# A change to a kernel

A Trainium2 kernel in raw Bass. Each change is traced through the code before it is run; then its result is given, and at the end why.

## The inputs

From the reference program:

~~~python
D_MODEL = 1024
BATCH = 1
SEQ = 256
DEPTH = 1
D_MIX = D_MODEL
HGRN_WIDTH = (3 * D_MIX) // 4
HGRN_DK = 128
HGRN_HEADS = HGRN_WIDTH // HGRN_DK
HGRN_DV = HGRN_WIDTH // HGRN_HEADS
HGRN_CHUNK = 64
ATTN_WIDTH = D_MIX - HGRN_WIDTH
ATTN_HEAD_DIM = 64
ATTN_HEADS = ATTN_WIDTH // ATTN_HEAD_DIM
ROT_DIM = ATTN_HEAD_DIM // 4
ROPE_THETA = 500000.0
MOBA_BLOCK = 256
MOBA_TOPK = 3
Q_BLOCK = 128
N_EXPERTS = 32
TOP_K = 4
D_FF = D_MODEL
SWIGLU_ALPHA = 1.702
SWIGLU_LIMIT = 7.0
MOE_BLOCK = 256
N_MOD = 6
RMS_EPS = 1e-6
D_PROJ = 4 * HGRN_WIDTH + 3 * ATTN_WIDTH
kernel_name = "hymba_hgrn2_moba_moe_block"
_drawn_inputs = setup_inputs
def setup_inputs(seed: int = 0) -> dict:
    key = jax.random.key(seed)
    ks = jax.random.split(key, 20)
    f32 = jnp.float32
    nrm = lambda k, shape, s: jax.random.normal(k, shape, f32) * s
    x = jax.random.normal(ks[0], (BATCH, SEQ, D_MODEL), f32)
    c = jax.random.normal(ks[1], (BATCH, D_MODEL), f32)
    offset = jax.random.randint(ks[2], (BATCH, 1), 0, 4096, dtype=jnp.int32)
    positions = offset + jnp.arange(SEQ, dtype=jnp.int32)[None, :]
    return {
        "x": x,
        "c": c,
        "positions": positions,
        "w_ada": nrm(ks[3], (DEPTH, D_MODEL, N_MOD * D_MODEL), 0.5 * D_MODEL ** -0.5),
        "b_ada": nrm(ks[4], (DEPTH, N_MOD * D_MODEL), 0.02),
        "norm1_g": 1.0 + nrm(ks[5], (DEPTH, D_MODEL), 0.02),
        "w_in": nrm(ks[6], (DEPTH, D_MODEL, D_PROJ), D_MODEL ** -0.5),
        "hgrn_lb_logits": nrm(ks[7], (DEPTH + 1, HGRN_WIDTH), 0.5),
        "hgrn_norm_g": 1.0 + nrm(ks[8], (DEPTH, HGRN_DV), 0.02),
        "attn_norm_g": 1.0 + nrm(ks[9], (DEPTH, ATTN_HEAD_DIM), 0.02),
        "w_out": nrm(ks[10], (DEPTH, D_MIX, D_MODEL), D_MIX ** -0.5),
        "norm2_g": 1.0 + nrm(ks[11], (DEPTH, D_MODEL), 0.02),
        "w_router": nrm(ks[12], (DEPTH, D_MODEL, N_EXPERTS), D_MODEL ** -0.5),
        "b_router": nrm(ks[13], (DEPTH, N_EXPERTS), 0.01),
        "w_gate_up": nrm(ks[14], (DEPTH, N_EXPERTS, D_MODEL, 2 * D_FF), D_MODEL ** -0.5),
        "b_gate_up": nrm(ks[15], (DEPTH, N_EXPERTS, 2 * D_FF), 0.02),
        "w_down": nrm(ks[16], (DEPTH, N_EXPERTS, D_FF, D_MODEL), D_FF ** -0.5),
        "b_down": nrm(ks[17], (DEPTH, N_EXPERTS, D_MODEL), 0.02),
        "final_norm_g": 1.0 + nrm(ks[18], (D_MODEL,), 0.02),
    }
def setup_inputs(seed=0):
    import zlib
    import numpy as np
    out = dict(_drawn_inputs(seed))
    spreads = {}
    factors = {'norm1_g': 5.565,
     'hgrn_lb_logits': 3.691,
     'hgrn_norm_g': 7.068,
     'attn_norm_g': 40.224,
     'norm2_g': 16.255,
     'b_router': 29.782,
     'b_gate_up': 30.618,
     'b_down': 64.0,
     'final_norm_g': 8.311}
    for name, (base, spread) in spreads.items():
        noise = np.random.default_rng([zlib.crc32(name.encode()), seed]).standard_normal(out[name].shape)
        drawn = base * np.exp(spread * noise) if base else spread * noise
        out[name] = __import__('jax').numpy.asarray(drawn.astype(out[name].dtype))
    for name, factor in factors.items():
        out[name] = (out[name] * factor).astype(out[name].dtype)
    return out
~~~

## The kernel

This version passes the check below. Parts that the changes do not touch are left out, as marked.

~~~python
import math
from contextlib import ExitStack
import numpy as np
import concourse.bass as bass
from concourse import mybir
F32 = mybir.dt.float32
F32R = mybir.dt.float32r
I32 = mybir.dt.int32
U32 = mybir.dt.uint32
U8 = mybir.dt.uint8
ALU = mybir.AluOpType
ACT = mybir.ActivationFunctionType
AX = mybir.AxisListType
P = 128
D = 1024
T = 256
TT = T // P
KC = D // P
HEADS = 6
HW_ = HEADS * P
AH = 4
HD = 64
AW = AH * HD
ROT = HD // 4
HALF = ROT // 2
THETA = 500000.0
NE = 32
TOPK = 4
FF = D
CAP = 64
PASSES = T // CAP
EPS = 1e-6
ALPHA = 1.702
LIMIT = 7.0
U = 2048
SLOTS = 12
PRE = 4
GU_UNITS = 4
NU = 12
F32_UNIT = 10
SPLIT = [u for u in range(NU) if u != F32_UNIT]
BUFS = 3
BUF = {u: u % BUFS for u in SPLIT}
SG = {"a": slice(0, 4), "b": slice(2, 4)}
AT = {"a": slice(0, 4), "b": slice(4, 6)}
WIN_UNITS = 15
CG = 256
NEG = -1e30
MOD_BANKS = (6, 7, 0, 1, 2)
ROWS = 3 * KC + 2 * HEADS
def stream_plan():
    plan = [("ada1", k) for k in range(KC)]
    for j in range(WIN_UNITS):
        plan += [("win", j), ("ada2", j)]
    plan.append(("ada2", WIN_UNITS))
    plan += [("wout", j) for j in range(D // CG)]
    return plan
def decoder_block(nc, x, c, positions, w_ada, b_ada, norm1_g, w_in, lb_logits, hgrn_g, attn_g,
# ... lines 59 to 65 left out
    with ExitStack() as ctx:
        def sb(name, shape, dt=F32):
            return ctx.enter_context(nc.sbuf_tensor(name, shape, dt))
        def sem(name):
            return ctx.enter_context(nc.semaphore(name))
        ps = ctx.enter_context(nc.psum_tensor("ps", [P, 8 * 512], F32))
        def bank(b, n=1):
            return ps[:, b * 512:(b + n) * 512]
        ring = sb("ring", [P, SLOTS * U])
        whi = sb("whi", [P, BUFS, U], F32R)
        with nc.sbuf_tensor("ht", [P, KC, T], F32) as ht:
            pass
        wlo = sb("wlo", [P, BUFS, U], F32R)
        xg = sb("xg", [P, KC, 2, CAP], F32R)
        at = sb("at", [P, 6, 2, CAP], F32R)
        xs = sb("xs", [P, TT, D])
        hb = sb("hb", [P, TT, D])
        mod = sb("mod", [P, 4, D])
        yacc = sb("yacc", [P, TT, D])
        def slot(s):
            return ring[:, s * U:(s + 1) * U]
        arena_at = [PRE * U]
        def arena(n):
            a = arena_at[0]
            arena_at[0] += n
            assert arena_at[0] <= SLOTS * U
            return ring[:, a:a + n]
# ... lines 93 to 117 left out
        guT = sb("guT", [P, 8, CAP])
        sgz = sb("sgz", [P, 4, 2, CAP])
        pe_ = sb("pe_", [P, TT, CAP])
        gts = sb("gts", [P, T])
        bgu = sb("bgu", [P, NE, 16])
        posx = sb("posx", [P, TT, PASSES * NE + 1])
# ... lines 124 to 126 left out
        ident = sb("ident", [P, P])
# ... lines 128 to 130 left out
        iota_s = sb("iota_s", [P, TT, CAP])
# ... lines 132 to 134 left out
        count_i = sb("count_i", [P, 1], I32)
        sg = sgz[:, :, 0, :]
# ... lines 137 to 144 left out
        sums = small[:, 24:36]
# ... lines 146 to 161 left out
        outs = mod[:, 2, :]
        gate2 = mod[:, 3, :]
        gfin = hb[:, 1, :]
        ld = {n: sem("ld_" + n) for n in
              "x c pos rows ada2_bias bgu hg ag wr br g2 bdown gfin".split()}
        raw = [sem(f"raw{s}") for s in range(SLOTS)]
        sig = {n: sem("s_" + n) for n in
               """ident consts masks_iota csil colsT ada1 a1 lb_max lb_done bguT bgu_read ssq rsq rstd rs1
               h1 h1T h1T_act h1T_dve sin_arg sins rot aT aT_copied sc_even sc sc_read sc_ready expd pT pT_copied
               o_att o_att_read aatt_ms aatt_sq cross cross_copied oh oh_sq oh_ms oh_rs oh_read hg_read hg_cat
               oT oT_act oT_dve ada2 mod_copied g2_read acc0 x1 ssq2 rms2 rs2 h2 h2T h2T_act h2T_dve logits v8 e4 gates
               routed cum bd y_zero npass out_rms out_ssq out_rs fin stored ofin""".split()}
        win_sig = sem("win_sig")
        act_evac = sem("act_evac")
        ada1_dve = sem("ada1_dve")
# ... lines 177 to 189 left out
        hi_rdy = sem("hi_rdy")
        lo_rdy = sem("lo_rdy")
        used = sem("used")
        m = {n: sem("m_" + n) for n in
             """xg_hi xg ga p pg gt gt_cp gua_cp gub_cp ta tb bias_a bias_b g_a g_b sig_a sig_b
             a_a a_b ah_a ah_b al_a al_b cb0 cb1 y0 y1 out_cp u_a u_b t""".split()}
        def buffer_user(u):
            before = [v for v in SPLIT if v < u and BUF[v] == BUF[u]]
            return before[-1] + 1 + NU if before else max(v for v in SPLIT if BUF[v] == BUF[u]) + 1
# ... lines 199 to 202 left out
        def landed(eng, key):
            n = place[key]
            eng.wait_ge(raw[n % PRE], 16 * (n // PRE + 1))
        def used_by(eng, key):
            kind, j = key
            s = {"ada1": ada1_dve, "win": win_pe, "wout": wout_pe, "ada2": ada_dve}[kind]
            eng.wait_ge(s, j + 1)
# ... lines 210 to 214 left out
        def unit_src(kind, j):
            if kind == "ada1":
                return ada_v[0, :, j, 0:U]
            if kind == "ada2":
                return ada_v[0, :, j % KC, U * (1 + j // KC):U * (2 + j // KC)]
            if kind == "win":
                return win_v[0, :, :, win_col[j]:win_col[j] + CG]
            return wout_v[0, :, :, CG * j:CG * (j + 1)]
        def model_chunk(k):
            return slice(k // 2 * 2 * P + k % 2, (k // 2 + 1) * 2 * P, 2)
        def expert_load(sp, e, u):
            dst = slot(u)
            if u < 2 * GU_UNITS:
                half, k2 = u // GU_UNITS, u % GU_UNITS
                src = w_gate_up[0, e, k2 * 2 * P:(k2 + 1) * 2 * P, :]
                src = src.rearrange("(p k) (g n) -> p (k g) n", p=P, g=2)[:, :, half * 512:(half + 1) * 512]
                sp.dma_start(dst.rearrange("p (k n) -> p k n", k=4), src).then_inc(raw[u], 16)
            else:
                k2 = u - 2 * GU_UNITS
                src = w_down[0, e, k2 * 2 * P:(k2 + 1) * 2 * P, :].rearrange("(k p) n -> p k n", p=P)
                sp.dma_start(dst.rearrange("p (k n) -> p k n", k=2), src).then_inc(raw[u], 16)
# ... lines 236 to 288 left out
        def _(pool):
            own = [0]
            def link(ins):
                own[0] += 1
                ins.then_inc(pool_c, 1)
                pool.wait_ge(pool_c, own[0])
# ... lines 295 to 335 left out
                return
            pool.wait_ge(sig["g2_read"], 1)
            pool.memset(yacc[:, :, :], 0.0).then_inc(sig["y_zero"], 1)
            pool.wait_ge(sig["npass"], 1)
            turns = pool.value_load(count_i[0:1, 0:1], min_val=NE, max_val=NE * PASSES)
            with pool.Fori(0, turns) as i:
                e = pool.snap(i & (NE - 1))
# ... lines 343 to 348 left out
        def _(act):
            own = [0]
            def link(ins):
                own[0] += 1
                ins.then_inc(act_c, 1)
                act.wait_ge(act_c, own[0])
            A = nc.scalar.activation
# ... lines 356 to 392 left out
            def half_copy(name):
                act.wait_ge(sig[name], 1)
                nc.scalar.copy(ht[:, 0:KC // 2, :].rearrange("p k t -> p (k t)"), bank(4, 2)).then_inc(sig[name + "_act"], 1)
# ... lines 396 to 433 left out
            for j in range(8):
                act.wait_ge(sig["ada2"], j + 1)
                nc.scalar.copy(mod[:, j // 2, (j % 2) * 512:(j % 2 + 1) * 512], bank(MOD_BANKS[j % 5])).then_inc(sig["mod_copied"], 1)
            half_copy("oT")
            if debug:
                return
            act.wait_ge(sig["hg_cat"], TT)
            act.dma_start(yacc[:, 0, :], norm2_g.to_broadcast([P, D])).then_inc(ld["g2"], 16)
            for j in range(D // CG):
                act.wait_ge(sig["x1"], j + 1)
                if j:
                    act.wait_ge(sig["ssq2"], TT * j)
                for t in range(TT):
                    A(tmp2[:, t * CG:(t + 1) * CG], xs[:, t, j * CG:(j + 1) * CG], ACT.Square,
                      accum_out=ssq4[:, t, j:j + 1]).then_inc(sig["ssq2"], 1)
            act.dma_start(mod[0:NE, 0, :], b_down[0]).then_inc(ld["bdown"], 16)
            act.wait_ge(sig["rms2"], 1)
            A(rstd, rstd, ACT.Sqrt).then_inc(sig["rs2"], 1)
            half_copy("h2T")
            act.wait_ge(sig["v8"], 1)
            A(e4, e4, ACT.Exp).then_inc(sig["e4"], 1)
            act.wait_ge(m["ga"], 1)
            nc.scalar.copy(xg[:, :, 0, :], bank(5).rearrange("p (k s) -> p k s", k=KC)).then_inc(m["xg_hi"], 1)
            act.wait_ge(sig["bd"], 1)
            turns = act.value_load(count_i[0:1, 0:1], min_val=NE, max_val=NE * PASSES)
            def hi(i, u):
                act.wait_ge(raw[u], i * 16 + (raw_base[u] + 16))
                act.wait_ge(used, i * NU + buffer_user(u))
                nc.scalar.copy(whi[:, BUF[u], :], slot(u)).then_inc(hi_rdy, 1)
            def silu_part(i, s):
                act.wait_ge(m["g_" + s], i + 1)
                A(sg, guT[:, 0:4, :], ACT.Sigmoid, scale=ALPHA).then_inc(m["sig_" + s], 1)
            def act_hi(i, s):
                act.wait_ge(m["a_" + s], i + 1)
                nc.scalar.copy(at[:, AT[s], 0, :], sg[:, SG[s], :]).then_inc(m["ah_" + s], 1)
            def first_part(i):
                hi(i, 0)
                act.wait_ge(m["gt"], i + 1)
                nc.scalar.copy(gts[:, :], ps[:, 4 * 512:4 * 512 + T]).then_inc(m["gt_cp"], 1)
                hi(i, 1)
                act.wait_ge(used, i * NU + NU)
                nc.scalar.copy(outs, bank(6, 2)).then_inc(m["out_cp"], 1)
                for u in range(2, 6):
                    hi(i, u)
                act.wait_ge(used, i * NU + (NU + GU_UNITS))
                nc.scalar.copy(gu_a, bank(0, 2)).then_inc(m["gua_cp"], 1)
                for u in range(6, 9):
                    hi(i, u)
            def second_part(i):
                silu_part(i, "a")
                act_hi(i, "a")
                hi(i, 9)
                act.wait_ge(used, i * NU + (NU + 2 * GU_UNITS))
                nc.scalar.copy(gu_b, bank(2, 2)).then_inc(m["gub_cp"], 1)
                act.wait_ge(m["ga"], i + 2)
                nc.scalar.copy(xg[:, :, 0, :], bank(5).rearrange("p (k s) -> p k s", k=KC)).then_inc(m["xg_hi"], 1)
                hi(i, 11)
                silu_part(i, "b")
                act_hi(i, "b")
            first_part(0)
            with act.Fori(0, act.snap(turns - 1)) as i:
                second_part(i)
                first_part(act.snap(i + 1))
            second_part(act.snap(turns - 1))
            act.wait_ge(m["gt"], turns + 1)
            nc.scalar.copy(gts[:, :], ps[:, 4 * 512:4 * 512 + T]).then_inc(m["gt_cp"], 1)
            act.wait_ge(used, turns * NU + NU)
            nc.scalar.copy(outs, bank(6, 2)).then_inc(m["out_cp"], 1)
            act.dma_start(gfin, final_g.rearrange("(a d) -> a d", a=1).to_broadcast([P, D])).then_inc(ld["gfin"], 16)
            for n, t in enumerate((1, 0)):
                act.wait_ge(sig["ofin"], n + 1)
                A(hb[:, 0, :], xs[:, t, :], ACT.Square,
                  accum_out=ssq[:, t:t + 1]).then_inc(sig["out_ssq"], 1)
                act.wait_ge(sig["out_rms"], n + 1)
                A(rstd[:, t:t + 1], rstd[:, t:t + 1], ACT.Sqrt).then_inc(sig["out_rs"], 1)
        @block.tensor
        def _(pe):
            mm = nc.tensor.matmul
            def turn_all(src, name, ready):
                for t in range(TT):
                    pe.wait_ge(ready, t + 1)
                    for k in range(KC):
                        last = nc.tensor.transpose(ps[:, 2048 + k * T + t * P:2048 + k * T + (t + 1) * P],
                                                   src[:, t, k * P:(k + 1) * P], ident[:, :])
                last.then_inc(sig[name], 1)
# ... lines 519 to 547 left out
            def attention_turn():
                pe.wait_ge(sct_done, 2)
                pe.wait_ge(sig["rot"], 1)
                for ch in range(4):
                    for t in range(TT):
                        last = nc.tensor.transpose(ps[:, 3 * 512 + ch * T + t * P:3 * 512 + ch * T + (t + 1) * P],
                                                   aqk[:, t * 2 * AW + ch * P:t * 2 * AW + (ch + 1) * P], ident[:, :])
                last.then_inc(sig["aT"], 1)
# ... lines 556 to 568 left out
            def attention_pt():
                pe.wait_ge(sct_done, 6)
                pe.wait_ge(sig["expd"], 1)
                for j in range(12):
                    last = nc.tensor.transpose(ps[:, 3 * 512 + j * P:3 * 512 + (j + 1) * P], pb[:, j, :], ident[:, :])
                last.then_inc(sig["pT"], 1)
            def attention_out():
                pe.wait_ge(sig["pT_copied"], 1)
                for h in range(AH):
                    o = ps[:, 3 * 512 + h * HD:3 * 512 + (h + 1) * HD]
                    mm(o, pt[:, h, :], av[:, 0, h * HD:(h + 1) * HD], start=True, stop=True)
                    o = ps[:, 3 * 512 + AW + h * HD:3 * 512 + AW + (h + 1) * HD]
                    for s in range(TT):
                        last = mm(o, pt[:, 4 + 2 * h + s, :], av[:, s, h * HD:(h + 1) * HD],
                                  start=(s == 0), stop=(s == 1))
                last.then_inc(sig["o_att"], 1)
# ... lines 585 to 675 left out
                    last = mm(ps[:, t * NE:(t + 1) * NE], ht[:, k, t * P:(t + 1) * P], wr[:, k, :],
                              start=(k == 0), stop=(k == KC - 1))
            last.then_inc(sig["logits"], 1)
            pe.wait_ge(ld["bdown"], 16)
            for n in range(2):
                last = mm(bank(6 + n), ident[0:NE, :], mod[0:NE, 0, n * 512:(n + 1) * 512], start=True, stop=True)
            last.then_inc(sig["bd"], 1)
            pe.wait_ge(sig["routed"], 1)
            mm(ps[:, 512:512 + NE], tri[:, :], msk[:, 0, :], start=True, stop=True)
            mm(ps[:, 512 + NE:512 + 2 * NE], tri[:, :], msk[:, 1, :], start=True, stop=False)
            mm(ps[:, 512 + NE:512 + 2 * NE], ones[:, :], msk[:, 0, :], start=False, stop=True)
            mm(ps[:, 512 + 2 * NE:512 + 3 * NE], ones[:, :], msk[:, 0, :], start=True, stop=False)
            mm(ps[:, 512 + 2 * NE:512 + 3 * NE], ones[:, :], msk[:, 1, :], start=False, stop=True).then_inc(sig["cum"], 1)
            pe.wait_ge(sig["gates"], 1)
            for t in range(TT):
                last = nc.tensor.transpose(ps[:, 4 * 512 + t * P:4 * 512 + (t + 1) * P], gate_pad[:, t, :], ident[:, :])
            last.then_inc(m["gt"], 1)
            def gather():
                for k in range(KC):
                    for t in range(TT):
                        last = mm(ps[:, 5 * 512 + k * CAP:5 * 512 + (k + 1) * CAP], hb[:, t, model_chunk(k)],
                                  pe_[:, t, :], start=(t == 0), stop=(t == TT - 1))
                last.then_inc(m["ga"], 1)
            def turn_gates():
                for t in range(TT):
                    last = nc.tensor.transpose(ps[:, 4 * 512 + t * P:4 * 512 + (t + 1) * P],
                                               pg[:, t, :, :].rearrange("p a s -> p (a s)"), ident[:, :])
                last.then_inc(m["gt"], 1)
            def combine(t):
                for n in range(2):
                    last = mm(bank((2, 6)[t] + n), gts[:, t * P:(t + 1) * P], outs[:, n * 512:(n + 1) * 512],
                              start=True, stop=True)
                last.then_inc(m["cb%d" % t], 1)
            def turn_gu(src, name):
                for ch in range(8):
                    last = mm(ps[:, 4 * 512 + ch * CAP:4 * 512 + (ch + 1) * CAP], src[:, ch * P:(ch + 1) * P],
                              twin[:, :], start=True, stop=True)
                last.then_inc(m[name], 1)
            pe.wait_ge(m["p"], 1)
            gather()
            pe.wait_ge(sig["npass"], 1)
            turns = pe.value_load(count_i[0:1, 0:1], min_val=NE, max_val=NE * PASSES)
            with pe.Fori(0, turns) as i:
                def unit(u, b0, lhs, first, k0):
                    for part, w in ((0, whi[:, BUF[u], :]), (1, wlo[:, BUF[u], :])):
                        pe.wait_ge((hi_rdy, lo_rdy)[part], i * len(SPLIT) + (SPLIT.index(u) + 1 + part * len(SPLIT)))
                        for k in range(2):
                            for n in range(2):
                                last = mm(bank(b0 + n), lhs[:, k0 + k, :, :].rearrange("p a s -> p (a s)"),
                                          w[:, (2 * k + n) * 512:(2 * k + n + 1) * 512],
                                          start=(first and part == 0 and k == 0),
                                          stop=(u % GU_UNITS == GU_UNITS - 1 and part == 1 and k == 1))
                    last.then_inc(used, 1)
                def unit_f32(u):
                    pe.wait_ge(raw[u], i * 16 + (raw_base[u] + 16))
                    for k in range(2):
                        for n in range(2):
                            last = mm(bank(6 + n), sgz[:, k, :, :].rearrange("p a s -> p (a s)"),
                                      slot(u)[:, (2 * k + n) * 512:(2 * k + n + 1) * 512],
                                      start=False, stop=False)
                    last.then_inc(used, 1)
                pe.wait_ge(m["xg"], i + 1)
                unit(0, 0, xg, True, 0)
                pe.wait_ge(m["out_cp"], i + 1)
# ... lines 740 to 773 left out
        def _(dve):
            own = [0]
            V = nc.vector
            def link(ins):
                own[0] += 1
                ins.then_inc(dve_c, 1)
                dve.wait_ge(dve_c, own[0])
            def mean_to_rsqrt(dst, src, n, done, sqrt_sem):
                V.tensor_scalar(dst, src, 1.0 / n, EPS, ALU.mult, ALU.add).then_inc(sig[done], 1)
                dve.wait_ge(sig[sqrt_sem], 1)
                link(V.reciprocal(dst, dst))
            V.memset(sums[:, 0:1], 0.0).then_inc(used, NU)
            V.memset(sums[:, 1:2], 0.0).then_inc(lo_rdy, len(SPLIT))
            V.memset(mod[:, :, :], 0.0).then_inc(sig["acc0"], 1)
            dve.wait_ge(sig["csil"], 1)
            link(V.tensor_tensor(csil, csil, crow, ALU.mult))
            for k in range(KC):
                landed(dve, ("ada1", k))
                w = slot(place[("ada1", k)] % PRE)
                if k == 0:
                    V.tensor_scalar(ada1, w, csil[:, 0:1], None, ALU.mult).then_inc(ada1_dve, 1)
                else:
                    V.scalar_tensor_tensor(out=ada1, in0=w, scalar=csil[:, k:k + 1], in1=ada1,
# ... lines 797 to 862 left out
            def half_copy(name):
                dve.wait_ge(sig[name], 1)
                V.tensor_copy(ht[:, KC // 2:KC, :].rearrange("p k t -> p (k t)"), bank(6, 2)).then_inc(sig[name + "_dve"], 1)
            dve.wait_ge(ld["ada2_bias"], 16)
            def accumulate(j):
                landed(dve, ("ada2", j))
                a = mod[:, 2 * (j // KC):2 * (j // KC) + 2, :].rearrange("p a d -> p (a d)")
                V.scalar_tensor_tensor(out=a, in0=slot(place[("ada2", j)] % PRE), scalar=csil[:, j % KC:j % KC + 1],
                                       in1=a, op0=ALU.mult, op1=ALU.add).then_inc(ada_dve, 1)
                dve.wait_ge(ada_dve, j + 1)
# ... lines 873 to 915 left out
            def merge(lv):
                b0 = 3 * (lv % 2)
                for g in range(2):
                    dve.wait_ge(lev_done[g], lv + 1)
                if lv:
                    dve.wait_ge(sct_done, lv)
                V.copy_predicated(sct.rearrange("p (j n) -> p j n", n=P),
                                  masks[:, lv, :].unsqueeze(1).to_broadcast([P, 12, P]),
                                  bank(b0, 3).rearrange("p (j n) -> p j n", n=P)).then_inc(sct_done, 1)
# ... lines 925 to 954 left out
            def softmax_sum():
                dve.wait_ge(sig["expd"], 1)
                late = pb[:, 4:12, :].rearrange("p (h s) n -> p h (s n)", h=AH)
                V.tensor_reduce(asum[:, 0:4], pb[:, 0:4, :], AX.X, ALU.add)
                link(V.tensor_reduce(asum[:, 4:8], late, AX.X, ALU.add))
                link(V.reciprocal(amax, asum))
            oa = pb.rearrange("p b s -> p (b s)")[:, 0:512].rearrange("p (j d) -> p j d", d=HD)
            ob = pb.rearrange("p b s -> p (b s)")[:, 512:1024].rearrange("p (j d) -> p j d", d=HD)
            def attention_norm():
                dve.wait_ge(sig["o_att"], 1)
                V.tensor_tensor(oa, bank(3).rearrange("p (j d) -> p j d", d=HD),
                                amax.unsqueeze(2).to_broadcast([P, 8, HD]), ALU.mult).then_inc(sig["o_att_read"], 1)
                dve.wait_ge(sig["o_att_read"], 1)
                link(V.tensor_tensor(ob, oa, oa, ALU.mult))
                link(V.tensor_reduce(asum, ob, AX.X, ALU.add))
                V.tensor_scalar(asum, asum, 1.0 / HD, EPS, ALU.mult, ALU.add).then_inc(sig["aatt_ms"], 1)
            def attention_cat():
                dve.wait_ge(sig["aatt_sq"], 1)
                link(V.reciprocal(asum, asum))
                link(V.tensor_tensor(oa, oa, asum.unsqueeze(2).to_broadcast([P, 8, HD]), ALU.mult))
                for t in range(TT):
                    V.tensor_tensor(hb[:, t, HW_:D].rearrange("p (h d) -> p h d", h=AH), oa[:, 4 * t:4 * t + 4, :],
                                    agrow.unsqueeze(1).to_broadcast([P, AH, HD]), ALU.mult)
# ... lines 978 to 1030 left out
            for j in range(D // CG):
# ... lines 1032 to 1035 left out
                xv = xs[:, :, j * CG:(j + 1) * CG]
                V.tensor_tensor(xv, xv, mv, ALU.add).then_inc(sig["x1"], 1)
                dve.wait_ge(sig["x1"], j + 1)
                if not debug:
                    link(V.tensor_tensor(hb[:, :, j * CG:(j + 1) * CG], xv,
                                         mod[:, 2, j * CG:(j + 1) * CG].unsqueeze(1).to_broadcast([P, TT, CG]), ALU.mult))
            if debug:
                return
            dve.wait_ge(sig["ssq2"], TT * (D // CG))
            link(V.tensor_reduce(ssq, ssq4, AX.X, ALU.add))
            mean_to_rsqrt(rstd, ssq, D, "rms2", "rs2")
            for t in range(TT):
                V.scalar_tensor_tensor(out=hb[:, t, :], in0=hb[:, t, :], scalar=rstd[:, t:t + 1], in1=mod[:, 1, :],
                                       op0=ALU.mult, op1=ALU.add).then_inc(sig["h2"], 1)
            half_copy("h2T")
            dve.wait_ge(sig["logits"], 1)
            dve.wait_ge(ld["br"], 16)
            lg = tmp2[:, 0:TT * NE].rearrange("p (t e) -> p t e", t=TT)
            V.memset(gate_pad, 0.0)
# ... lines 1055 to 1058 left out
            V.tensor_tensor(e4, v8[:, :, 0:TOPK], v8[:, :, 0:1].to_broadcast([P, TT, TOPK]),
                            ALU.subtract).then_inc(sig["v8"], 1)
            V.max_index(ismall[:, 0:8], v8[:, 0, :], lg[:, 0, :])
            link(V.max_index(ismall[:, 8:16], v8[:, 1, :], lg[:, 1, :]))
            link(V.tensor_copy(idf, ismall[:, :].rearrange("p (t k) -> p t k", t=TT)))
            hot = tmp2[:, 0:TT * TOPK * NE].rearrange("p (t k e) -> p t k e", t=TT, k=TOPK)
            link(V.tensor_tensor(hot, iota_e[:, :].unsqueeze(1).unsqueeze(1).to_broadcast([P, TT, TOPK, NE]),
                                 idf[:, :, 0:TOPK].unsqueeze(3).to_broadcast([P, TT, TOPK, NE]), ALU.is_equal))
            V.tensor_reduce(msk[:, :, :], hot.rearrange("p t k e -> p t e k"), AX.X, ALU.add).then_inc(sig["routed"], 1)
            dve.wait_ge(sig["e4"], 1)
            link(V.tensor_reduce(esum, e4, AX.X, ALU.add))
# ... lines 1070 to 1073 left out
            V.tensor_copy(gate_pad[:, :, 0:NE], gate[:, :, :]).then_inc(sig["gates"], 1)
            dve.wait_ge(sig["cum"], 1)
            cum = ps[:, 512:512 + 2 * NE].rearrange("p (t e) -> p t e", t=TT)
            pos = tmp2[:, 256:256 + TT * NE].rearrange("p (t e) -> p t e", t=TT)
            link(V.tensor_tensor(pos, cum, msk[:, :, :], ALU.mult))
            V.tensor_reduce(cnt[:, 0:1], ps[:, 512 + 2 * NE:512 + 3 * NE], AX.X, ALU.max)
            for p_ in range(PASSES):
                last = V.tensor_scalar(posx[:, :, p_ * NE:(p_ + 1) * NE], pos, -1.0 - CAP * p_, None, ALU.add)
            link(last)
            for p_ in range(1, PASSES):
                last = V.tensor_scalar(cnt[:, p_:p_ + 1], cnt[:, 0:1], p_ * CAP + 0.5, float(NE), ALU.is_gt, ALU.mult)
            link(last)
            link(V.tensor_reduce(cnt[:, 0:1], cnt[:, 1:PASSES], AX.X, ALU.add))
            V.tensor_scalar(count_i[:, :], cnt[:, 0:1], float(NE), None, ALU.add).then_inc(sig["npass"], 1)
            dve.wait_ge(sig["y_zero"], 1)
            def one_hot(i):
                col = posx[:, :, i:i + 1] if isinstance(i, int) else posx[:, :, bass.ds(i, 1)]
                V.tensor_tensor(pe_[:, :, :], iota_s[:, :, :], col.to_broadcast([P, TT, CAP]),
                                ALU.is_equal).then_inc(m["p"], 1)
            one_hot(0)
            dve.wait_ge(m["xg_hi"], 1)
            g5 = bank(5).rearrange("p (k s) -> p k s", k=KC)
            V.tensor_tensor(xg[:, :, 1, :], g5, xg[:, :, 0, :].bitcast(F32), ALU.subtract).then_inc(m["xg"], 1)
            dve.wait_ge(sig["npass"], 1)
            turns = dve.value_load(count_i[0:1, 0:1], min_val=NE, max_val=NE * PASSES)
            with dve.Fori(0, turns) as i:
                e = dve.snap(i & (NE - 1))
                def lo(u):
                    dve.wait_ge(hi_rdy, i * len(SPLIT) + (SPLIT.index(u) + 1))
                    dve.wait_ge(used, i * NU + buffer_user(u))
                    V.tensor_tensor(wlo[:, BUF[u], :], slot(u), whi[:, BUF[u], :].bitcast(F32),
                                    ALU.subtract).then_inc(lo_rdy, 1)
                def half_in(s, h):
                    dve.wait_ge(m["t" + s], i + 1)
                    bias = bgu[:, bass.ds(e, 1), :].rearrange("p a (g c) -> p (a g) c", g=2)[:, :, 4 * h:4 * h + 4]
                    V.tensor_tensor(guT[:, :, :].rearrange("p (g c) s -> p g c s", g=2),
                                    bank(4).rearrange("p (g c s) -> p g c s", g=2, c=4),
                                    bias.unsqueeze(3).to_broadcast([P, 2, 4, CAP]), ALU.add).then_inc(m["bias_" + s], 1)
                    dve.wait_ge(m["bias_" + s], i + 1)
                    V.tensor_scalar(guT[:, 0:4, :], guT[:, 0:4, :], LIMIT, None, ALU.min).then_inc(m["g_" + s], 1)
                    V.tensor_scalar(guT[:, 4:8, :], guT[:, 4:8, :], LIMIT, -LIMIT, ALU.min, ALU.max).then_inc(m["u_" + s], 1)
                def half_act(s, h):
                    dve.wait_ge(m["u_" + s], i + 1)
                    V.scalar_tensor_tensor(out=guT[:, 4:8, :], in0=guT[:, 4:8, :], scalar=1.0, in1=guT[:, 0:4, :],
                                           op0=ALU.add, op1=ALU.mult).then_inc(m["t"], 1)
                    dve.wait_ge(m["t"], i * 2 + (h + 1))
                    dve.wait_ge(m["sig_" + s], i + 1)
                    V.tensor_tensor(sg, sg, guT[:, 4:8, :], ALU.mult).then_inc(m["a_" + s], 1)
                def half_lo(s):
                    dve.wait_ge(m["ah_" + s], i + 1)
                    V.tensor_tensor(at[:, AT[s], 1, :], sg[:, SG[s], :], at[:, AT[s], 0, :].bitcast(F32),
                                    ALU.subtract).then_inc(m["al_" + s], 1)
                for u in range(3):
                    lo(u)
                lo(3)
                dve.wait_ge(m["cb0"], i + 1)
                V.tensor_tensor(yacc[:, 0, :], yacc[:, 0, :], bank(2, 2), ALU.add).then_inc(m["y0"], 1)
                lo(4)
                dve.wait_ge(m["pg"], i + 1)
                one_hot(dve.snap(i + 1))
                for u in range(5, 8):
                    lo(u)
                half_in("a", 0)
                half_act("a", 0)
                dve.wait_ge(m["cb1"], i + 1)
                V.tensor_tensor(yacc[:, 1, :], yacc[:, 1, :], bank(6, 2), ALU.add).then_inc(m["y1"], 1)
                half_lo("a")
                lo(8)
                lo(9)
                dve.wait_ge(m["xg_hi"], i + 2)
                V.tensor_tensor(xg[:, :, 1, :], g5, xg[:, :, 0, :].bitcast(F32), ALU.subtract).then_inc(m["xg"], 1)
                half_in("b", 1)
                half_act("b", 1)
                half_lo("b")
                lo(11)
            for t in range(TT):
                dve.wait_ge(m["y%d" % t], turns)
                link(V.tensor_tensor(yacc[:, t, :], yacc[:, t, :], gate2, ALU.mult))
                link(V.tensor_tensor(xs[:, t, :], xs[:, t, :], yacc[:, t, :], ALU.add))
            for t in (1, 0):
                dve.wait_ge(m["cb%d" % t], turns + 1)
                link(V.tensor_tensor(yacc[:, t, :], bank((2, 6)[t], 2), gate2, ALU.mult))
                V.tensor_tensor(xs[:, t, :], xs[:, t, :], yacc[:, t, :], ALU.add).then_inc(sig["ofin"], 1)
            dve.wait_ge(ld["gfin"], 16)
            for n, t in enumerate((1, 0)):
                r_ = rstd[:, t:t + 1]
                dve.wait_ge(sig["out_ssq"], n + 1)
                V.tensor_scalar(r_, ssq[:, t:t + 1], 1.0 / D, EPS, ALU.mult, ALU.add).then_inc(sig["out_rms"], 1)
                dve.wait_ge(sig["out_rs"], n + 1)
                link(V.reciprocal(r_, r_))
                V.scalar_tensor_tensor(out=xs[:, t, :], in0=xs[:, t, :], scalar=r_, in1=gfin,
                                       op0=ALU.mult, op1=ALU.mult).then_inc(sig["fin"], 1)
_INS = ["x", "c", "positions", "w_ada", "b_ada", "norm1_g", "w_in", "hgrn_lb_logits", "hgrn_norm_g", "attn_norm_g",
        "w_out", "norm2_g", "w_router", "b_router", "w_gate_up", "b_gate_up", "w_down", "b_down", "final_norm_g"]
DEBUG = False
def kernel(**inputs):
# ... lines 1170 to 1173 left out
    for name in _INS:
        a = np.ascontiguousarray(inputs[name])
        arrays[f"in_{name}_dram"] = a
        args.append(nc.dram_tensor(f"in_{name}_dram", a.shape, mybir.dt.from_np(a.dtype), kind="ExternalInput").ap())
    args.append(nc.dram_tensor("out_dram", (1, T, D), F32, kind="ExternalOutput").ap())
# ... lines 1179 to 1182 left out
~~~

## The check

Each version is built for the chip and then run in the instruction-level simulator with its race detector on. The run must end, and the outputs must be finite and agree with the reference within bounds. A version can fail by a data race, a semaphore race, a deadlock, NaN or inf, wrong values, a read of memory that it has not written, or a refusal by the build. The simulator fills memory that was never written with NaN and refuses most reads of bytes that still belong to an earlier tile. The race detector takes semaphore waits and drains, with what follows from them, as order. Queue order serves between TensorE's matmuls and transposes, except in the row-tile case below; on another engine it does not order a compute instruction's write after an earlier compute instruction's read, whatever the distance. It also counts as data races, when nothing orders them, two engines on one PSUM bank and 32-partition quadrant, reads included; two matmuls from different row tiles of one tiling mode into one bank and quadrant; and two Pool instructions in which different Q7 cores both read or both write the same 16 partitions, the cores being counted from each operand's start partition. A wait on an engine's compute instruction covers its earlier compute instructions. Most reads of SBUF or PSUM bytes last written under another tensor's name are refused, padding included.

## Change 1, to the kernel above

~~~diff
--- before.py
+++ after.py
@@ -170,7 +170,7 @@
                h1 h1T h1T_act h1T_dve sin_arg sins rot aT aT_copied sc_even sc sc_read sc_ready expd pT pT_copied
                o_att o_att_read aatt_ms aatt_sq cross cross_copied oh oh_sq oh_ms oh_rs oh_read hg_read hg_cat
                oT oT_act oT_dve ada2 mod_copied g2_read acc0 x1 ssq2 rms2 rs2 h2 h2T h2T_act h2T_dve logits v8 e4 gates
-               routed cum bd y_zero npass out_rms out_ssq out_rs fin stored ofin""".split()}
+               routed cum s2_read y_zero npass out_rms out_ssq out_rs fin stored ofin""".split()}
         win_sig = sem("win_sig")
         act_evac = sem("act_evac")
         ada1_dve = sem("ada1_dve")
@@ -192,7 +192,7 @@
         used = sem("used")
         m = {n: sem("m_" + n) for n in
              """xg_hi xg ga p pg gt gt_cp gua_cp gub_cp ta tb bias_a bias_b g_a g_b sig_a sig_b
-             a_a a_b ah_a ah_b al_a al_b cb0 cb1 y0 y1 out_cp u_a u_b t""".split()}
+             a_a a_b ah_a ah_b al_a al_b cb0 cb1 y0 y1 out_cp u_a u_b ug_a ug_b""".split()}
         def buffer_user(u):
             before = [v for v in SPLIT if v < u and BUF[v] == BUF[u]]
             return before[-1] + 1 + NU if before else max(v for v in SPLIT if BUF[v] == BUF[u]) + 1
@@ -336,6 +336,8 @@
                 return
             pool.wait_ge(sig["g2_read"], 1)
             pool.memset(yacc[:, :, :], 0.0).then_inc(sig["y_zero"], 1)
+            pool.wait_ge(sig["s2_read"], D // CG)
+            pool.memset(outs, 0.0).then_inc(m["out_cp"], 1)
             pool.wait_ge(sig["npass"], 1)
             turns = pool.value_load(count_i[0:1, 0:1], min_val=NE, max_val=NE * PASSES)
             with pool.Fori(0, turns) as i:
@@ -446,15 +448,13 @@
                 for t in range(TT):
                     A(tmp2[:, t * CG:(t + 1) * CG], xs[:, t, j * CG:(j + 1) * CG], ACT.Square,
                       accum_out=ssq4[:, t, j:j + 1]).then_inc(sig["ssq2"], 1)
-            act.dma_start(mod[0:NE, 0, :], b_down[0]).then_inc(ld["bdown"], 16)
+            act.wait_ge(m["out_cp"], 1)
+            act.dma_start(outs[0:NE, :], b_down[0]).then_inc(ld["bdown"], 16)
             act.wait_ge(sig["rms2"], 1)
             A(rstd, rstd, ACT.Sqrt).then_inc(sig["rs2"], 1)
             half_copy("h2T")
             act.wait_ge(sig["v8"], 1)
             A(e4, e4, ACT.Exp).then_inc(sig["e4"], 1)
-            act.wait_ge(m["ga"], 1)
-            nc.scalar.copy(xg[:, :, 0, :], bank(5).rearrange("p (k s) -> p k s", k=KC)).then_inc(m["xg_hi"], 1)
-            act.wait_ge(sig["bd"], 1)
             turns = act.value_load(count_i[0:1, 0:1], min_val=NE, max_val=NE * PASSES)
             def hi(i, u):
                 act.wait_ge(raw[u], i * 16 + (raw_base[u] + 16))
@@ -466,14 +466,20 @@
             def act_hi(i, s):
                 act.wait_ge(m["a_" + s], i + 1)
                 nc.scalar.copy(at[:, AT[s], 0, :], sg[:, SG[s], :]).then_inc(m["ah_" + s], 1)
-            def first_part(i):
+            def first_part(i, first=False):
                 hi(i, 0)
                 act.wait_ge(m["gt"], i + 1)
                 nc.scalar.copy(gts[:, :], ps[:, 4 * 512:4 * 512 + T]).then_inc(m["gt_cp"], 1)
                 hi(i, 1)
-                act.wait_ge(used, i * NU + NU)
-                nc.scalar.copy(outs, bank(6, 2)).then_inc(m["out_cp"], 1)
-                for u in range(2, 6):
+                if first:
+                    hi(i, 2)
+                    act.wait_ge(m["ga"], 1)
+                    nc.scalar.copy(xg[:, :, 0, :], bank(5).rearrange("p (k s) -> p k s", k=KC)).then_inc(m["xg_hi"], 1)
+                else:
+                    act.wait_ge(used, i * NU + NU)
+                    nc.scalar.copy(outs, bank(6, 2)).then_inc(m["out_cp"], 1)
+                    hi(i, 2)
+                for u in range(3, 6):
                     hi(i, u)
                 act.wait_ge(used, i * NU + (NU + GU_UNITS))
                 nc.scalar.copy(gu_a, bank(0, 2)).then_inc(m["gua_cp"], 1)
@@ -490,7 +496,7 @@
                 hi(i, 11)
                 silu_part(i, "b")
                 act_hi(i, "b")
-            first_part(0)
+            first_part(0, first=True)
             with act.Fori(0, act.snap(turns - 1)) as i:
                 second_part(i)
                 first_part(act.snap(i + 1))
@@ -676,10 +682,6 @@
                     last = mm(ps[:, t * NE:(t + 1) * NE], ht[:, k, t * P:(t + 1) * P], wr[:, k, :],
                               start=(k == 0), stop=(k == KC - 1))
             last.then_inc(sig["logits"], 1)
-            pe.wait_ge(ld["bdown"], 16)
-            for n in range(2):
-                last = mm(bank(6 + n), ident[0:NE, :], mod[0:NE, 0, n * 512:(n + 1) * 512], start=True, stop=True)
-            last.then_inc(sig["bd"], 1)
             pe.wait_ge(sig["routed"], 1)
             mm(ps[:, 512:512 + NE], tri[:, :], msk[:, 0, :], start=True, stop=True)
             mm(ps[:, 512 + NE:512 + 2 * NE], tri[:, :], msk[:, 1, :], start=True, stop=False)
@@ -713,12 +715,13 @@
                 last.then_inc(m[name], 1)
             pe.wait_ge(m["p"], 1)
             gather()
+            pe.wait_ge(ld["bdown"], 16)
             pe.wait_ge(sig["npass"], 1)
             turns = pe.value_load(count_i[0:1, 0:1], min_val=NE, max_val=NE * PASSES)
             with pe.Fori(0, turns) as i:
                 def unit(u, b0, lhs, first, k0):
                     for part, w in ((0, whi[:, BUF[u], :]), (1, wlo[:, BUF[u], :])):
-                        pe.wait_ge((hi_rdy, lo_rdy)[part], i * len(SPLIT) + (SPLIT.index(u) + 1 + part * len(SPLIT)))
+                        pe.wait_ge((hi_rdy, lo_rdy)[part], i * len(SPLIT) + (SPLIT.index(u) + 1 + len(SPLIT)))
                         for k in range(2):
                             for n in range(2):
                                 last = mm(bank(b0 + n), lhs[:, k0 + k, :, :].rearrange("p a s -> p (a s)"),
@@ -784,6 +787,7 @@
                 link(V.reciprocal(dst, dst))
             V.memset(sums[:, 0:1], 0.0).then_inc(used, NU)
             V.memset(sums[:, 1:2], 0.0).then_inc(lo_rdy, len(SPLIT))
+            V.memset(sums[:, 2:3], 0.0).then_inc(hi_rdy, len(SPLIT))
             V.memset(mod[:, :, :], 0.0).then_inc(sig["acc0"], 1)
             dve.wait_ge(sig["csil"], 1)
             link(V.tensor_tensor(csil, csil, crow, ALU.mult))
@@ -1037,8 +1041,10 @@
                 V.tensor_tensor(xv, xv, mv, ALU.add).then_inc(sig["x1"], 1)
                 dve.wait_ge(sig["x1"], j + 1)
                 if not debug:
-                    link(V.tensor_tensor(hb[:, :, j * CG:(j + 1) * CG], xv,
-                                         mod[:, 2, j * CG:(j + 1) * CG].unsqueeze(1).to_broadcast([P, TT, CG]), ALU.mult))
+                    V.tensor_tensor(hb[:, :, j * CG:(j + 1) * CG], xv,
+                                    mod[:, 2, j * CG:(j + 1) * CG].unsqueeze(1).to_broadcast([P, TT, CG]),
+                                    ALU.mult).then_inc(sig["s2_read"], 1)
+                    dve.wait_ge(sig["s2_read"], j + 1)
             if debug:
                 return
             dve.wait_ge(sig["ssq2"], TT * (D // CG))
@@ -1048,6 +1054,10 @@
                 V.scalar_tensor_tensor(out=hb[:, t, :], in0=hb[:, t, :], scalar=rstd[:, t:t + 1], in1=mod[:, 1, :],
                                        op0=ALU.mult, op1=ALU.add).then_inc(sig["h2"], 1)
             half_copy("h2T")
+            def one_hot(i):
+                col = posx[:, :, i:i + 1] if isinstance(i, int) else posx[:, :, bass.ds(i, 1)]
+                V.tensor_tensor(pe_[:, :, :], iota_s[:, :, :], col.to_broadcast([P, TT, CAP]),
+                                ALU.is_equal).then_inc(m["p"], 1)
             dve.wait_ge(sig["logits"], 1)
             dve.wait_ge(ld["br"], 16)
             lg = tmp2[:, 0:TT * NE].rearrange("p (t e) -> p t e", t=TT)
@@ -1080,72 +1090,76 @@
             for p_ in range(PASSES):
                 last = V.tensor_scalar(posx[:, :, p_ * NE:(p_ + 1) * NE], pos, -1.0 - CAP * p_, None, ALU.add)
             link(last)
+            one_hot(0)
             for p_ in range(1, PASSES):
                 last = V.tensor_scalar(cnt[:, p_:p_ + 1], cnt[:, 0:1], p_ * CAP + 0.5, float(NE), ALU.is_gt, ALU.mult)
             link(last)
             link(V.tensor_reduce(cnt[:, 0:1], cnt[:, 1:PASSES], AX.X, ALU.add))
             V.tensor_scalar(count_i[:, :], cnt[:, 0:1], float(NE), None, ALU.add).then_inc(sig["npass"], 1)
             dve.wait_ge(sig["y_zero"], 1)
-            def one_hot(i):
-                col = posx[:, :, i:i + 1] if isinstance(i, int) else posx[:, :, bass.ds(i, 1)]
-                V.tensor_tensor(pe_[:, :, :], iota_s[:, :, :], col.to_broadcast([P, TT, CAP]),
-                                ALU.is_equal).then_inc(m["p"], 1)
-            one_hot(0)
-            dve.wait_ge(m["xg_hi"], 1)
-            g5 = bank(5).rearrange("p (k s) -> p k s", k=KC)
-            V.tensor_tensor(xg[:, :, 1, :], g5, xg[:, :, 0, :].bitcast(F32), ALU.subtract).then_inc(m["xg"], 1)
             dve.wait_ge(sig["npass"], 1)
             turns = dve.value_load(count_i[0:1, 0:1], min_val=NE, max_val=NE * PASSES)
-            with dve.Fori(0, turns) as i:
+            def lo(i, u):
+                dve.wait_ge(hi_rdy, i * len(SPLIT) + (SPLIT.index(u) + 1 + len(SPLIT)))
+                dve.wait_ge(used, i * NU + buffer_user(u))
+                V.tensor_tensor(wlo[:, BUF[u], :], slot(u), whi[:, BUF[u], :].bitcast(F32),
+                                ALU.subtract).then_inc(lo_rdy, 1)
+            def tokens_lo(n):
+                dve.wait_ge(m["xg_hi"], n)
+                V.tensor_tensor(xg[:, :, 1, :], bank(5).rearrange("p (k s) -> p k s", k=KC),
+                                xg[:, :, 0, :].bitcast(F32), ALU.subtract).then_inc(m["xg"], 1)
+            def half_in(i, s, h):
                 e = dve.snap(i & (NE - 1))
-                def lo(u):
-                    dve.wait_ge(hi_rdy, i * len(SPLIT) + (SPLIT.index(u) + 1))
-                    dve.wait_ge(used, i * NU + buffer_user(u))
-                    V.tensor_tensor(wlo[:, BUF[u], :], slot(u), whi[:, BUF[u], :].bitcast(F32),
-                                    ALU.subtract).then_inc(lo_rdy, 1)
-                def half_in(s, h):
-                    dve.wait_ge(m["t" + s], i + 1)
-                    bias = bgu[:, bass.ds(e, 1), :].rearrange("p a (g c) -> p (a g) c", g=2)[:, :, 4 * h:4 * h + 4]
-                    V.tensor_tensor(guT[:, :, :].rearrange("p (g c) s -> p g c s", g=2),
-                                    bank(4).rearrange("p (g c s) -> p g c s", g=2, c=4),
-                                    bias.unsqueeze(3).to_broadcast([P, 2, 4, CAP]), ALU.add).then_inc(m["bias_" + s], 1)
-                    dve.wait_ge(m["bias_" + s], i + 1)
-                    V.tensor_scalar(guT[:, 0:4, :], guT[:, 0:4, :], LIMIT, None, ALU.min).then_inc(m["g_" + s], 1)
-                    V.tensor_scalar(guT[:, 4:8, :], guT[:, 4:8, :], LIMIT, -LIMIT, ALU.min, ALU.max).then_inc(m["u_" + s], 1)
-                def half_act(s, h):
-                    dve.wait_ge(m["u_" + s], i + 1)
-                    V.scalar_tensor_tensor(out=guT[:, 4:8, :], in0=guT[:, 4:8, :], scalar=1.0, in1=guT[:, 0:4, :],
-                                           op0=ALU.add, op1=ALU.mult).then_inc(m["t"], 1)
-                    dve.wait_ge(m["t"], i * 2 + (h + 1))
-                    dve.wait_ge(m["sig_" + s], i + 1)
-                    V.tensor_tensor(sg, sg, guT[:, 4:8, :], ALU.mult).then_inc(m["a_" + s], 1)
-                def half_lo(s):
-                    dve.wait_ge(m["ah_" + s], i + 1)
-                    V.tensor_tensor(at[:, AT[s], 1, :], sg[:, SG[s], :], at[:, AT[s], 0, :].bitcast(F32),
-                                    ALU.subtract).then_inc(m["al_" + s], 1)
+                dve.wait_ge(m["t" + s], i + 1)
+                bias = bgu[:, bass.ds(e, 1), :].rearrange("p a (g c) -> p (a g) c", g=2)[:, :, 4 * h:4 * h + 4]
+                V.tensor_tensor(guT[:, :, :].rearrange("p (g c) s -> p g c s", g=2),
+                                bank(4).rearrange("p (g c s) -> p g c s", g=2, c=4),
+                                bias.unsqueeze(3).to_broadcast([P, 2, 4, CAP]), ALU.add).then_inc(m["bias_" + s], 1)
+                dve.wait_ge(m["bias_" + s], i + 1)
+                V.tensor_scalar(guT[:, 0:4, :], guT[:, 0:4, :], LIMIT, None, ALU.min).then_inc(m["g_" + s], 1)
+                V.tensor_scalar(guT[:, 4:8, :], guT[:, 4:8, :], LIMIT, -LIMIT, ALU.min, ALU.max).then_inc(m["u_" + s], 1)
+            def half_act(i, s):
+                dve.wait_ge(m["u_" + s], i + 1)
+                V.scalar_tensor_tensor(out=guT[:, 4:8, :], in0=guT[:, 4:8, :], scalar=1.0, in1=guT[:, 0:4, :],
+                                       op0=ALU.add, op1=ALU.mult).then_inc(m["ug_" + s], 1)
+                dve.wait_ge(m["ug_" + s], i + 1)
+                dve.wait_ge(m["sig_" + s], i + 1)
+                V.tensor_tensor(sg, sg, guT[:, 4:8, :], ALU.mult).then_inc(m["a_" + s], 1)
+            def half_lo(i, s):
+                dve.wait_ge(m["ah_" + s], i + 1)
+                V.tensor_tensor(at[:, AT[s], 1, :], sg[:, SG[s], :], at[:, AT[s], 0, :].bitcast(F32),
+                                ALU.subtract).then_inc(m["al_" + s], 1)
+            def add_share(i, t):
+                dve.wait_ge(m["cb%d" % t], i + 1)
+                V.tensor_tensor(yacc[:, t, :], yacc[:, t, :], bank((2, 6)[t], 2), ALU.add).then_inc(m["y%d" % t], 1)
+            def first_part(i):
                 for u in range(3):
-                    lo(u)
-                lo(3)
-                dve.wait_ge(m["cb0"], i + 1)
-                V.tensor_tensor(yacc[:, 0, :], yacc[:, 0, :], bank(2, 2), ALU.add).then_inc(m["y0"], 1)
-                lo(4)
+                    lo(i, u)
+            def second_part(i):
+                lo(i, 3)
+                add_share(i, 0)
+                lo(i, 4)
                 dve.wait_ge(m["pg"], i + 1)
                 one_hot(dve.snap(i + 1))
                 for u in range(5, 8):
-                    lo(u)
-                half_in("a", 0)
-                half_act("a", 0)
-                dve.wait_ge(m["cb1"], i + 1)
-                V.tensor_tensor(yacc[:, 1, :], yacc[:, 1, :], bank(6, 2), ALU.add).then_inc(m["y1"], 1)
-                half_lo("a")
-                lo(8)
-                lo(9)
-                dve.wait_ge(m["xg_hi"], i + 2)
-                V.tensor_tensor(xg[:, :, 1, :], g5, xg[:, :, 0, :].bitcast(F32), ALU.subtract).then_inc(m["xg"], 1)
-                half_in("b", 1)
-                half_act("b", 1)
-                half_lo("b")
-                lo(11)
+                    lo(i, u)
+                half_in(i, "a", 0)
+                half_act(i, "a")
+                add_share(i, 1)
+                half_lo(i, "a")
+                lo(i, 8)
+                lo(i, 9)
+                tokens_lo(i + 2)
+                half_in(i, "b", 1)
+                half_act(i, "b")
+                half_lo(i, "b")
+                lo(i, 11)
+            first_part(0)
+            tokens_lo(1)
+            with dve.Fori(0, dve.snap(turns - 1)) as i:
+                second_part(i)
+                first_part(dve.snap(i + 1))
+            second_part(dve.snap(turns - 1))
             for t in range(TT):
                 dve.wait_ge(m["y%d" % t], turns)
                 link(V.tensor_tensor(yacc[:, t, :], yacc[:, t, :], gate2, ALU.mult))
~~~

### Trace

1. Hunks in order.
   - Semaphore `bd` becomes `s2_read`.
   - `m["t"]` becomes `ug_a`/`ug_b`.
   - Pool zeroes `outs` (`mod[:, 2, :]`) after `s2_read` 4 and increments `out_cp`.
   - ACT: the `b_down` DMA now targets `outs[0:NE, :]`. The `ga` wait, the xg copy and the `bd` wait in front of `act.value_load` go away.
   - ACT `first_part` gains `first=True`, with the xg copy after `hi(0, 2)` and no `outs` copy.
   - PE: the two bias matmuls into banks 6 and 7 go, a `bdown` wait is placed after `gather()`, and the `hi_rdy` thresholds grow by 11.
   - DVE: a memset increments `hi_rdy` by 11, the `hb` product increments `s2_read`, and `one_hot(0)` moves before the `cnt` arithmetic.
   - DVE: the loop is split, so `lo` 0..2 of pass 0 precede `tokens_lo(1)`.

2. Names. Does a printed use of `bd` or `m["t"]` survive? Both printed `bd` uses are removed. `half_act` used `m["t"]` with `i * 2 + (h + 1)` and now uses `ug_s` with `i + 1`. Each `ug_s` gets one increment per pass: 1, 2, ..., turns. Closed.

3. `outs` zeroing. Can Pool write `mod` row 2 while it is still read? The reader is the `hb` product, one per j, with `then_inc(sig["s2_read"], 1)`. `D // CG` is 4, and Pool waits for 4. The earlier writes by ACT's copies and DVE precede those products through their waits. The DMA into rows 0..31 follows `act.wait_ge(m["out_cp"], 1)`, so it comes after the memset. Pool also waits `g2_read` first. That increment is in omitted lines, but no printed line after the x1 loop contains it, and the passing code needs it before `y_zero`. Nothing printed makes it depend on ACT passing the new wait.

4. Bias value. Before, bank 6/7 held `ident[0:NE, :]` transposed times `b_down`: rows 0..31 equal `b_down` and the others are zero. Now `outs` has the same rows directly, with zeros below. The first gates come from `gate_pad`, zero beyond column 31. PE waits `bdown` 16 before the loop and `out_cp` 1 in trip 0, so `combine` sees the same operand.

5. `out_cp` counts. Pool gives 1. ACT copies give 2..turns inside the loop and turns + 1 at the end. PE waits `i + 1`. Could Pool's increment and an ACT increment race? ACT waits `out_cp` 1 before any of its own. Closed by `act.wait_ge(m["out_cp"], 1)`.

6. `hi_rdy` counts. `SPLIT` has 11 entries. The DVE memset gives 11. ACT `hi(0, 0)` gives 12, and both PE part 0 and `lo(0, 0)` wait for 0 + 1 + 11 = 12. The last unit, 11, has index 10: 22. In pass 1, unit 0 needs 11 + 12 = 23. Is the DVE increment ordered before ACT's? ACT has waited `v8`, a later DVE instruction, which covers the memset. Agreed. The written columns `sums[:, 0:1]`, `1:2` and `2:3` are distinct.

7. Starting the split early. `wlo` shares bytes with the closed `ht`. Does `lo(0, 0)` write it while the router matmuls read `ht`? DVE waited `logits`, whose increment is on the last of them. For `whi`, `buffer_user(0)` is 10, `buffer_user(1)` is 8 and `buffer_user(2)` is 12. `used` starts at 12, so the `used` waits of `hi` 0..2 are met without PE. Slots 0..2 are below `PRE`, outside the arena.

8. Deadlock in pass 0. ACT: `hi(0,0)`, `gt` 1, `hi(0,1)`, `hi(0,2)`, `ga` 1, xg copy. DVE: `lo` 0, 1, 2, then `tokens_lo(1)` waits `xg_hi` 1. PE: gather, then `xg` 1, unit 0, `used` 13. `hi(0,3)` waits 1 + 12 = 13. No cycle. Middle pass 1: `second_part(0)` waits `ga` 2 and gives `xg_hi` 2, for which `tokens_lo(2)` waits. In the last pass, `second_part(turns - 1)` still builds tokens turns + 1, as the old loop did.

9. `one_hot(0)` moved. It reads `posx`, whose last writer is linked just before. `pe_` has no earlier gather reader. The cum bank 1 is read by `pos` and `cnt` before that link's wait, while `gather` writes bank 5. PE's first bank 0/1 write follows `npass`. No bank conflict appears there.

10. The removed ACT block and its waits. Before, `act.wait_ge(m["ga"], 1)` stood ahead of `turns = act.value_load(count_i[0:1, 0:1], ...)`. The chain was: gather waits `m["p"]` 1, raised by `one_hot(0)`, which came after `V.tensor_scalar(count_i[:, :], ...)`. That ordered the load. Now the ACT lines are `act.wait_ge(sig["v8"], 1)`, the Exp incrementing `e4`, then `act.value_load(count_i...)`. Does any wait there cover `count_i`? The `v8` increment is on DVE's subtraction, long before the `count_i` write. No `npass` wait exists on ACT, though PE, Pool and DVE each have one. Reaching `ga` later, inside `first_part`, is too late.

11. Which comes first, load or write? DVE stops at `dve.wait_ge(sig["e4"], 1)`, then needs `gates`, `cum`, two rounds of `cnt` arithmetic and several links before writing `count_i`. ACT only has to issue the Exp and load. On engine and sequencer instructions the Trainium skill (PSUM page) states that a sequencer-only instruction does not wait for engine work to complete. Even if the load waited for the Exp, the long DVE and PE chain still follows. `count_i` is its own `sb("count_i", [P, 1], I32)`, and no printed line writes it earlier. So the load meets bytes never written, and the value is not in 32..128.

12. Consequence. The same missing order also leaves the later DVE write racing with ACT's read, but that pair is complete only when the write happens. The unwritten read, with its `min_val=NE, max_val=NE * PASSES` range, comes first. `turns` would then drive ACT's loop with garbage.

13. Weighing. The other edits close: bias path, counts, aliasing and pass-0 order. The ACT load of `count_i` without an order after `npass` is the fault, met on any plausible schedule. The forecast is a read of unwritten memory. A data-race report on `count_i` is the close alternative if the register load itself is not refused.

Verdict before the run: it reads memory that it has not written, or goes out of bounds (chance of passing: 4 in 100).

### Result

The version read memory that it had not written, or went out of bounds.

~~~text
RuntimeError: Attempt to read data for sbuf tensor count_i (id: 35) accessed memory that's uninitialized
~~~

## Trying a fix

Steps 10 and 11 found this: the `count_i` of the message is the tensor that ACT's `value_load` reads with no wait on `npass`. The repair gives ACT the `npass` 1 wait that PE, Pool and DVE already have, and leaves the `ga` wait in `first_part`.

~~~diff
--- before.py
+++ after.py
@@ -456,4 +456,5 @@
             act.wait_ge(sig["v8"], 1)
             A(e4, e4, ACT.Exp).then_inc(sig["e4"], 1)
+            act.wait_ge(sig["npass"], 1)
             turns = act.value_load(count_i[0:1, 0:1], min_val=NE, max_val=NE * PASSES)
             def hi(i, u):
~~~

The `npass` increment sits on the instruction that writes `count_i`, so the load follows the write. DVE reaches it after `e4`, `gates` and `cum`; ACT has already raised `e4`, and PE's work up to there needs nothing later from ACT, so no cycle forms. No count changes. The remaining risk is a second fault in the restructured first pass, such as a left-out line that frees arena bytes on `m["p"]`, which now rises earlier. Chance of passing: 88 in 100.

The patched version passed the check.

The run confirms that the added wait ends the refused read and that no second fault shows in the simulator; the patched version was not run on a chip. The patch cures the fault. It gives up a possible overlap: `hi` 0..2 of pass 0 now stand behind `npass`. The wait and the load could both follow `first_part(0, first=True)`, which does not use `turns`. The forecast's arena risk was a guess at left-out lines.

## Why change 1 failed

An engine's register load of a count needs a wait that covers the write, or a drain with what follows from it. Before the change, `ga` gave that order through `one_hot(0)`. The change also moved `one_hot(0)` ahead of the write, so `ga` alone would no longer prove it. The Trainium skill's architecture overview says engines synchronise only through semaphores: with no wait to hold the load, a chip could load whatever the bytes held before the write, and ACT's trip count could differ from the other engines' (not run).

The trace in hindsight. Step 10 decided it, by rebuilding the old chain, and step 11, by placing the write after DVE's wait for `e4`. Recounted: `hi_rdy` 11 + 1 = 12 and 11 + 11 = 22 for pass 0, 23 for pass 1's unit 0; `buffer_user` 10, 8, 12; `out_cp` 1 from Pool, 2..turns, then turns + 1. Step 3 leaned in part on left-out lines for the `g2_read` increment. The message settles step 13's doubt: the unwritten read is refused before any race is reported. The patched version, which keeps the other edits, passes the simulator, which supports steps 3 to 9 there.

To carry over. When a wait is moved or removed, list every later read on that engine which it covered through a chain, a register load of a count included, and check whether a reordering on the producer's side has also broken that chain.
